# A change to a kernel

A Trainium2 kernel in raw Bass. Each change is traced through the code before it is run; then its result is given, and at the end why.

## The inputs

From the reference program:

~~~python
D_MODEL = 1024
BATCH = 1
SEQ = 256
DEPTH = 1
DEC_BATCH = 1
DEC_SEQ = 2048
PAST_LEN = 256
GRID_W = 64
N_HEADS_A = 8
HEAD_DIM = 64
W_A = N_HEADS_A * HEAD_DIM
W_B = 512
CONV_K = 31
CONV_PAD = CONV_K // 2
WIN_R_MAX = 8
WIN_C = 16
EPS = 1e-6
PROJ_SPLITS = (W_A, 2 * W_A, 3 * W_A, 4 * W_A, 4 * W_A + 2 * W_B, 4 * W_A + 3 * W_B)
D_IN = 4 * W_A + 3 * W_B + 2 * D_MODEL
kernel_name = "gated_natten_conformer_prefix_diffusion"
_drawn_inputs = setup_inputs
def setup_inputs(seed: int = 0) -> dict:
    key = jax.random.key(seed)
    ks = jax.random.split(key, 20)
    n = jax.random.normal
    f32 = jnp.float32
    return {
        "x_prompt": n(ks[0], (BATCH, SEQ, D_MODEL), f32),
        "x_sample": n(ks[1], (DEC_BATCH, DEC_SEQ, D_MODEL), f32),
        "cache_k": n(ks[2], (DEC_BATCH, DEPTH, PAST_LEN, N_HEADS_A, HEAD_DIM), f32),
        "cache_v": n(ks[3], (DEC_BATCH, DEPTH, PAST_LEN, N_HEADS_A, HEAD_DIM), f32),
        "c": n(ks[4], (DEC_BATCH, D_MODEL), f32),
        "c_ctx": n(ks[5], (D_MODEL,), f32),
        "rms_g": 1.0 + 0.1 * n(ks[6], (DEPTH, D_MODEL), f32),
        "w_ada": 0.5 * D_MODEL ** -0.5 * n(ks[7], (DEPTH, D_MODEL, 3 * D_MODEL), f32),
        "b_ada": 0.01 * n(ks[8], (DEPTH, 3 * D_MODEL), f32),
        "w_in": D_MODEL ** -0.5 * n(ks[9], (DEPTH, D_MODEL, D_IN), f32),
        "b_in": 0.01 * n(ks[10], (DEPTH, D_IN), f32),
        "rel_bias": 0.1 * n(ks[11], (DEPTH, N_HEADS_A, 2 * WIN_R_MAX - 1, 2 * WIN_C - 1), f32),
        "dw_w": CONV_K ** -0.5 * n(ks[12], (DEPTH, CONV_K, W_B), f32),
        "dw_b": 0.01 * n(ks[13], (DEPTH, W_B), f32),
        "ln_g": 1.0 + 0.1 * n(ks[14], (DEPTH, W_B), f32),
        "ln_b": 0.01 * n(ks[15], (DEPTH, W_B), f32),
        "w_proj_a": W_A ** -0.5 * n(ks[16], (DEPTH, W_A, D_MODEL), f32),
        "w_proj_b": W_B ** -0.5 * n(ks[17], (DEPTH, W_B, D_MODEL), f32),
        "w_out": D_MODEL ** -0.5 * n(ks[18], (DEPTH, D_MODEL, D_MODEL), f32),
        "final_g": 1.0 + 0.1 * n(ks[19], (D_MODEL,), f32),
    }
def setup_inputs(seed=0):
    import zlib
    import numpy as np
    out = dict(_drawn_inputs(seed))
    spreads = {}
    factors = {'cache_k': 8.0,
     'cache_v': 7.398,
     'b_ada': 4.474,
     'b_in': 6.309,
     'rel_bias': 64.0,
     'dw_b': 8.0,
     'ln_g': 7.644,
     'ln_b': 64.0}
    for name, (base, spread) in spreads.items():
        noise = np.random.default_rng([zlib.crc32(name.encode()), seed]).standard_normal(out[name].shape)
        drawn = base * np.exp(spread * noise) if base else spread * noise
        out[name] = __import__('jax').numpy.asarray(drawn.astype(out[name].dtype))
    for name, factor in factors.items():
        out[name] = (out[name] * factor).astype(out[name].dtype)
    return out
~~~

## The kernel

This version passes the check below. Parts that the changes do not touch are left out, as marked.

~~~python
from contextlib import ExitStack
import numpy as np
import concourse.bass as bass
from concourse import mybir
F32 = mybir.dt.float32
F32R = mybir.dt.float32r
BF16 = mybir.dt.bfloat16
ALU = mybir.AluOpType
ACT = mybir.ActivationFunctionType
AX_X = mybir.AxisListType.X
ds = bass.ds
P = 128
D = 1024
KC = D // P
LAT, CTX = 2048, 256
TOK = LAT + CTX
HEADS, DH = 8, 64
WA = WB = 512
TAPS, PAD = 31, 15
# ... lines 20 to 28 left out
R_BIN, R_DWB, R_LNG, R_LNB, R_RMS, R_BADA, R_C = 0, 44, 48, 52, 56, 64, 88
R_END = R_C + 2 * KC
CHUNKS = [(0, 512), (512, 512), (1024, 512), (1536, 512), (LAT, CTX)]
PREP = [0, 1, 2, 4, 3]
STEPS = [(c, k) for c in PREP for k in range(KC)]
TURNED_BY = list(range(4, 20)) + [21, 23, 24, 26, 28, 30, 31, 32] + list(range(33, 41))
GROUP_A = GROUP_B = None
HT_W = 8
UW = PAD + LAT + PAD + CTX + PAD
# ... lines 38 to 43 stand in the diff
    z = [("z", c + P * i) for c in (ZA0, ZB0) for i in range(4)]
    g = [("g", G0 + P * i) for i in range(16)]
    glu = [(("gate", GB0 + P * i), ("glu", GA0 + P * i)) for i in range(4)]
# ... lines 47 to 51 left out
def unit_list(blocks):
    units = [(blocks[n][0], n, c) for c in PREP[:4] for n in range(3)]
    units += [(blocks[n][0], n, 3) for n in range(3)]
    n = 3
    while n < len(blocks) - 3:
# ... lines 57 to 72 left out
def modulation(nc, io, cst, hT_hi, hT_lo):
# ... lines 74 to 126 left out
    taps_at, at = {}, 0
# ... lines 128 to 150 left out
    io.gate = nc.dram_tensor("gate_rows_dram", (2, D), F32, kind="Internal").ap()
    io.q_hi, io.q_lo = (nc.dram_tensor(f"q_{h}_rows", (WA, TOK), F32, kind="Internal").ap() for h in ("hi", "lo"))
    io.k_hi, io.k_lo = (nc.dram_tensor(f"k_{h}_rows", (WA, KW), F32, kind="Internal").ap() for h in ("hi", "lo"))
    io.mem = mem = nc.sbuf_base - 2 * KC * HT_W * 4 - 4 * D
    used = [0]
    def put(name, shape, dtype=F32, at=None):
        size = int(np.prod(shape[1:])) * 4
        if at is None:
            at = used[0]
            used[0] = (at + size + 31) // 32 * 32
        return nc.alloc_sbuf_tensor_at(name, shape, dtype, offset=mem + at), at
    io.stack = ctx = ExitStack()
    sem = lambda n: ctx.enter_context(nc.semaphore(n))
    h_hi, h_lo, hi_at, lo_at = {}, {}, {}, {}
    for c, (_, w) in enumerate(CHUNKS):
        h_hi[c], hi_at[c] = put(f"h_hi{c}", [P, KC, w], F32R)
        h_lo[c], lo_at[c] = put(f"h_lo{c}", [P, KC, w], F32R)
    w_hi, _ = put("w_hi", [P, 3, KC, P], F32R)
    w_lo, _ = put("w_lo", [P, 3, KC, P], F32R)
    raw, _ = put("w_raw", [P, 2, KC, P])
    ostg, out_at = put("out_stage", [P, 3, 512])
    ohi, _ = put("out_hi", [P, 3, 512], F32R, at=out_at)
    hf, hf_at = put("h_f32", [P, 3, 512])
    olo, _ = put("out_lo", [P, 3, 512], F32R, at=hf_at)
    silu_c, _ = put("silu_c", [P, 2 * KC])
    ssum, _ = put("ssum", [P, 18])
    tmp, _ = put("rms_tmp", [P, 4])
    rstd, _ = put("rstd", [P, 18])
    half, _ = put("minus_half", [P, 4])
    scale1, _ = put("scale1", [P, KC, 2], at=out_at + 1024)
    bias1, _ = put("scale_bias1", [P, KC], at=out_at + 1024 + 64)
    ones, _ = put("ones_col", [P, 1])
    u_buf, u_at = put("glu_out", [P, UW])
    acc, acc_at = put("conv_acc", [P, 2, 776])
    vbias, _ = put("v_bias", [P, WA])
    square = nc.alloc_sbuf_tensor_at("square", [P, D], BF16, offset=mem + u_at + 16384)
    rows, _ = put("param_rows", [P, P], at=out_at)
    c_rows, _ = put("cond_rows", [2 * KC, P], at=out_at + 512)
    taps, _ = put("tap_rows", [P, P], at=out_at + 1536)
# ... lines 190 to 196 stand in the diff
    gacc, _ = put("gate_acc", [P, 2, 256], at=acc_at)
    grow, _ = put("gate_row", [1, 2, 256], at=acc_at + 2048)
    gbias, _ = put("gate_bias", [1, 2, 256], at=acc_at + 4096)
# ... lines 200 to 209 stand in the diff
    half_set, ones_set, sq_done, rms_done, xn_done = sem("half_set"), sem("ones_set"), sem("sq_done"), sem("rms_done"), sem("xn_done")
    tr_done, hf_done, hi_done, lo_done = sem("tr_done"), sem("hf_done"), sem("h_hi_done"), sem("h_lo_done")
    w_in, w_hid, w_lod = [sem("w_in0"), sem("w_in1")], sem("w_hi_done"), sem("w_lo_done")
    mm, ev_act, ev_dve = sem("unit_mm"), sem("evac_act"), sem("evac_dve")
    out_d, conv_d = [sem(f"out_dma{s}") for s in range(3)], [sem("conv_dma0"), sem("conv_dma1")]
    u_pad, tap_done = sem("u_pad"), sem("tap_done")
    gacc_done, gmm_done, grow_done, grow_out = sem("gate_acc_done"), sem("gate_mm"), sem("gate_row_done"), sem("gate_row_out")
    gchain = sem("gate_chain")
    low_d, ck_in, full_done = [sem(f"low_dma{s}") for s in range(3)], sem("ck_in"), sem("k_full")
# ... lines 219 to 231 left out
    def load_w(sp, n):
        if n >= 2:
            sp.wait_ge(w_lod, n - 1)
        col = blocks[n][1]
        sp.dma_start(raw[:, n % 2], io.w_in[:, col:col + P].rearrange("(c p) n -> p c n", p=P)).then_inc(w_in[n % 2], 16)
# ... lines 237 to 244 stand in the diff
                sp.dma_start(wada[i][:, h], io.w_ada[:, col:col + 256].rearrange("(c p) n -> p c n", p=P)
                             ).then_inc(ada_in[i], 16)
        def load_gate(g):
# ... lines 248 to 252 left out
            sp.dma_start(wgate[:], io.w_ada[:, col:col + 256].rearrange("(c p) n -> p c n", p=P)).then_inc(gate_in, 16)
            sp.dma_start(gbias[:, g % 2], io.b_ada[col:col + 256].unsqueeze(0)).then_inc(gb_in[g % 2], 16)
        def store_gate(g):
            sp.wait_ge(grow_done, g + 1)
            sp.dma_start(io.gate[:, 256 * g:256 * g + 256].unsqueeze(0), grow[:]).then_inc(grow_out, 16)
        for r, a in ((0, io.c_ctx), (KC, io.c)):
# ... lines 259 to 270 stand in the diff
        pad3 = table_pad[:].rearrange("h (r c) -> h r c", c=BW_C)
        sp.dma_start(pad3[:, 4:19, 8:39], io.rel_bias).then_inc(tab_in, 16)
        load_w(sp, 3)
        sp.wait_ge(tr_done, 8)
        load_x(2)
        load_x(3)
        sp.wait_ge(tab_in, 16)
        for c in range(QC):
            sp.dma_start(io.table[:, c], table_pad[:, QC - 1 - c:QC - 1 - c + ST]).then_inc(tab_out, 16)
        load_w(sp, 4)
        sp.wait_ge(tr_done, 16)
        load_x(4)
        for u, (kind, n, c) in enumerate(units):
            if u in stores:
                s = slot_of[u]
                wait_evicted(sp, u)
                if kind in split_kinds:
                    row = blocks[n][1] - (Q0 if kind == "q" else K0)
                    at, w = (TOK, CTX) if kind == "ck" else CHUNKS[c]
# ... lines 290 to 312 left out
            if (n, c) == (2, 3):
                sp.wait_ge(tr_done, len(STEPS))
                load_gate(0)
                sp.dma_start(vbias[:], io.b_in[V0:V0 + WA].partition_broadcast(P)).then_inc(vb_in, 16)
# ... lines 317 to 325 left out
            for b, w in conv_stores.get(u, ()):
                j = 3 * b + w
                sp.wait_ge(tap_done, TAPS * (j + 1))
# ... lines 329 to 346 left out
    def za_stored(sp):
        for s in range(3):
            sp.wait_ge(out_d[s], za_out[s])
    def front_pool(pool):
# ... lines 351 to 360 stand in the diff
            pool.tensor_scalar(tmp[:, 0:w], ssum[:, t], 1.0 / D, EPS, ALU.mult, ALU.add).then_inc(rms_done, 1)
            pool.wait_ge(rms_done, 2 * j + 1)
            pool.tensor_tensor(rstd[:, t], tmp[:, 0:w], half[:, 0:w], ALU.pow).then_inc(rms_done, 1)
    def front_act(act, first_exponents):
        for r, a, n in ((R_BIN, io.b_in, 44), (R_DWB, io.dw_b, 4), (R_LNG, io.ln_g, 4), (R_LNB, io.ln_b, 4),
                        (R_RMS, io.rms_g, 8), (R_BADA, io.b_ada, 24)):
            act.dma_start(rows[r:r + n, :], a.rearrange("(r p) -> r p", p=P)).then_inc(rows_in, 16)
# ... lines 368 to 377 stand in the diff
                               accum_out=ssum[:, 4 * c + t:4 * c + t + 1]).then_inc(sq_done, 1)
                sq[0] += 1
        def high(n):
# ... lines 381 to 384 left out
            act.activation(w_hi[:, n % 3], raw[:, n % 2], ACT.Copy, scale=scale).then_inc(w_hid, 1)
        def modulate(s):
            c, k = STEPS[s]
            w, g = CHUNKS[c][1], 0 if c == 4 else 1
            if s < KC and s % 2 == 0:
                act.wait_ge(mod_done, 3 * (s // 2) + 3)
            act.wait_ge(tr_done, s + 1)
            if s >= 3:
                act.wait_ge(lo_done, s - 2)
            act.activation(hf[:, s % 3, 0:w], psX[:, s % 3, 0:w], ACT.Identity,
                           bias=cst.shift[:, k, g:g + 1], scale=cst.scale[:, k, g:g + 1]).then_inc(hf_done, 1)
        def evict(u):
# ... lines 397 to 400 left out
            w = CTX if kind in ("sk", "ck") else CHUNKS[c][1]
            func = {"z": ACT.Silu, "g": ACT.Sigmoid, "gate": ACT.Sigmoid}.get(kind, ACT.Identity)
            act.wait_ge(mm, u + 1)
            if kind == "gate":
# ... lines 405 to 410 left out
                act.activation(hf[:, i % 3, 0:w], ps[:, u % 4, 0:w], func, bias=bias_of(kind, col)).then_inc(ev_act, 1)
# ... lines 412 to 415 left out
            src = ps[:, u % 4, 0:w]
            if kind == "ck":
                act.activation(ohi[:, s, 0:w], src, ACT.Copy).then_inc(ev_act, 1)
            elif kind == "sk":
                act.activation(ostg[:, s, 0:w], src, ACT.Copy).then_inc(ev_act, 1)
            elif kind == "q" and c < 4:
                act.activation(grouped(ohi[:, s]), tile_order(src), func, bias=bias_of(kind, col)).then_inc(ev_act, 1)
            elif kind in ("q", "k"):
                if kind == "k" and c == 4:
                    act.activation(ostg[:, s, CTX:2 * CTX], src, func, bias=bias_of(kind, col)).then_inc(full_done, 1)
# ... lines 426 to 442 stand in the diff
            if i == 8:
                squares(2)
            if i == 15:
                squares(4)
            if i == 18:
                squares(3)
# ... lines 449 to 452 left out
        for u in range(12, len(units)):
            if u == len(units) - 2:
                first_exponents()
            evict(u)
            for n in done_after.get(u, ()):
# ... lines 458 to 471 stand in the diff
        dve.tensor_copy(cst.taps[:], ps_taps).then_inc(cols_out, 1)
# ... lines 473 to 482 stand in the diff
            dve.wait_ge(w_hid, n + 1)
            scale = -DH ** -0.5 if blocks[n][0] == "q" else 1.0
            dve.scalar_tensor_tensor(w_lo[:, n % 3], raw[:, n % 2], scale, w_hi[:, n % 3].bitcast(F32), ALU.mult,
                                     ALU.subtract).then_inc(w_lod, 1)
        def coefficients(i):
            dve.wait_ge(ada_mm, i + 1)
            if i == 0:
                dve.wait_ge(cols_out, 4)
            k = slice(2 * i, 2 * i + 2)
            wide = lambda a: a.unsqueeze(2).to_broadcast([P, 2, 2])
            dve.tensor_tensor(scale1[:, k], ps_ada[i % 2][:, 1], wide(bias1[:, k]), ALU.add
                              ).then_inc(mod_done, 1)
            dve.tensor_tensor(cst.shift[:, k], ps_ada[i % 2][:, 0],
                              wide(cst.cols[:, R_BADA + 2 * i:R_BADA + 2 * i + 2]), ALU.add).then_inc(mod_done, 1)
            dve.wait_ge(mod_done, 3 * i + 1)
            dve.tensor_tensor(cst.scale[:, k], scale1[:, k], wide(cst.cols[:, R_RMS + 2 * i:R_RMS + 2 * i + 2]),
                              ALU.mult).then_inc(mod_done, 1)
        def split(s):
            c, k = STEPS[s]
            w = CHUNKS[c][1]
            dve.wait_ge(hf_done, s + 1)
            if c == 4 and k == 0:
                dve.wait_ge(tab_out, 16 * QC)
            dve.tensor_copy(h_hi[c][:, k], hf[:, s % 3, 0:w]).then_inc(hi_done, 1)
            dve.wait_ge(hi_done, s + 1)
# ... lines 508 to 540 stand in the diff
            if g:
                dve.wait_ge(gmm_done, g)
            for kc in range(KC):
                for e in range(2):
                    by = silu_c[:, e * KC + kc:e * KC + kc + 1]
                    if kc == 0:
                        op = dve.tensor_scalar(gacc[:, e], wgate[:, kc], by, None, ALU.mult)
                    else:
                        dve.wait_ge(gchain, 14 * g + 2 * (kc - 1) + e + 1)
                        op = dve.scalar_tensor_tensor(gacc[:, e], wgate[:, kc], by, gacc[:, e], ALU.mult, ALU.add)
                    op.then_inc(gchain if kc < KC - 1 else gacc_done, 1)
        def gate_bias(g):
            dve.wait_ge(gmm_done, g + 1)
            dve.wait_ge(gb_in[g % 2], 16 * (g // 2) + 16)
            if g:
                dve.wait_ge(grow_out, 16 * g)
            dve.tensor_tensor(grow[:], psG[0:1].rearrange("p (e n) -> p e n", e=2),
                              gbias[:, g % 2].unsqueeze(1).to_broadcast([1, 2, 256]), ALU.add).then_inc(grow_done, 1)
        for u in range(12, len(units)):
            kind, n, c = units[u]
            col = blocks[n][1]
            if kind == "v":
                if n == 7 and c == 0:
                    dve.wait_ge(vb_in, 16)
# ... lines 565 to 569 left out
                dve.tensor_tensor(ostg[:, s, 256 * (c % 2):256 * (c % 2) + 256], ps[:, u % 4, 0:256],
                                  vbias[:, vcol], ALU.add).then_inc(ev_dve, 1)
# ... lines 572 to 589 left out
            if kind == "glu":
# ... lines 591 to 593 left out
                if c == 0 and b:
                    dve.wait_ge(tap_done, 3 * TAPS * b)
# ... lines 596 to 599 left out
                dve.scalar_tensor_tensor(u_buf[:, at:at + w], ps[:, u % 4, 0:w], cst.cols[:, col // P:col // P + 1],
                                         hf[:, sigs[u] % 3, 0:w], ALU.add, ALU.mult).then_inc(ev_dve, 1)
# ... lines 602 to 616 left out
            if u in taps_at:
                b, first, count = taps_at[u]
                for i in range(first, first + count):
                    w, k = divmod(i, TAPS)
                    j = 3 * b + w
                    src, dst = u_buf[:, CW * w + k:CW * w + k + CW], acc[:, j % 2, 0:CW]
                    tap = cst.taps[:, 4 * k + b:4 * k + b + 1]
                    if i == 0:
                        dve.wait_ge(ev_dve, on_dve[glu_last[b]])
                    if k == 0:
# ... lines 627 to 630 left out
                        op = dve.tensor_scalar(dst, src, tap, cst.cols[:, R_DWB + b:R_DWB + b + 1], ALU.mult, ALU.add)
                    else:
                        dve.wait_ge(tap_done, TAPS * j + k)
                        op = dve.scalar_tensor_tensor(dst, src, tap, dst, ALU.mult, ALU.add)
                    op.then_inc(tap_done, 1)
    def front_pe(pe, first_scores):
# ... lines 637 to 659 stand in the diff
            if k == 0:
                pe.wait_ge(xn_done, sum(CHUNKS[e][1] // P for e in PREP[:PREP.index(c) + 1]))
            if s >= 3:
                pe.wait_ge(hf_done, s - 2)
            for t in range(CHUNKS[c][1] // P):
                tr = pe.transpose(psX[:, s % 3, P * t:P * t + P], xs[c][:, t, P * k:P * k + P], cst.ident[:])
            tr.then_inc(tr_done, 1)
# ... lines 667 to 672 left out
        def products(u, k):
            kind, n, c = units[u]
            s = n % 3
            first, last = k == 0, k == KC - 1
            if kind == "v":
                e, at = (4, P * c - LAT) if P * c >= LAT else (c // 4, P * (c % 4))
                tok = slice(at, at + P)
                out = ps[:, u % 4, 0:256].rearrange("p (b n) -> p b n", b=2)
                pair = slice(s, s + 2)
                pe.matmul(out, h_hi[e][:, k, tok], w_hi[:, pair, k], start=first, stop=False)
                pe.matmul(out, h_hi[e][:, k, tok], w_lo[:, pair, k], start=False, stop=False)
                op = pe.matmul(out, h_lo[e][:, k, tok], w_hi[:, pair, k], start=False, stop=last)
            else:
                out = ps[:, u % 4, 0:CHUNKS[c][1]]
                pe.matmul(out, w_hi[:, s, k], h_hi[c][:, k], start=first, stop=False)
                pe.matmul(out, w_hi[:, s, k], h_lo[c][:, k], start=False, stop=False)
                op = pe.matmul(out, w_lo[:, s, k], h_hi[c][:, k], start=False, stop=last)
            if last:
                op.then_inc(mm, 1)
        def turn_keys(u):
# ... lines 693 to 697 left out
                pe.wait_ge(full_done, row // P + 1)
            for t in range(2):
# ... lines 700 to 732 stand in the diff
            gates_due[u + 3] = g
        for u in range(12, len(units)):
# ... lines 735 to 742 left out
            if u in gates_due:
# ... lines 744 to 748 left out
                if g:
                    pe.wait_ge(grow_done, g)
# ... lines 751 to 757 stand in the diff
def project(nc, io, cst, hT_hi, hT_lo, group, g, xn):
    return
QR, QC = 8, 16
BANDS = [(0, 12, 0), (4, 16, 1), (12, 16, 1), (20, 12, 2)]
SETS = [(0, 24, 0), (8, 32, 1), (24, 32, 1), (40, 24, 2)]
# ... lines 763 to 779 left out
def window_masks():
# ... lines 781 to 787 left out
    for (kc0, w, ct), b in zip(SETS, range(4)):
        c = QC * b + q % QC
        lo = np.clip(c - WIN_C // 2, 0, GRID - WIN_C)[:, None]
        kc = kc0 + np.arange(w)[None]
        cm[ct, :, :w] = np.where((kc >= lo) & (kc < lo + WIN_C), 0, MASKED)
    return rm, cm
def attend(nc, io, cst):
    ctx = io.stack
    sem = lambda n: ctx.enter_context(nc.semaphore(n))
    used = [0]
    def put(name, shape, dtype=F32):
        at = used[0]
        used[0] = (at + int(np.prod(shape[1:])) * 4 + 31) // 32 * 32
        return nc.alloc_sbuf_tensor_at(name, shape, dtype, offset=io.mem + at)
# ... lines 802 to 811 left out
    io.scores_at = used[0]
# ... lines 813 to 817 left out
    io.attn_end, io.room = 181280, nc.sbuf_top - io.mem
# ... lines 819 to 823 left out
    qk_in, v_in, win_in = [sem("qk_in0"), sem("qk_in1")], [sem("v_in0"), sem("v_in1")], sem("win_in")
    mask_in, z_in, zero_set = sem("mask_in"), [sem("z_in0"), sem("z_in1")], sem("zero_set")
    col_done, tab_done = sem("cols_done"), sem("tables_done")
    s_mm, red, exp_done = sem("scores_mm"), sem("minima"), sem("exp_done")
    tr_done, pt_dve, pt_act, pv_done, z_scaled = (sem("probs_turned"), sem("pt_dve"), sem("pt_act"), sem("pv_done"),
                                                  sem("z_scaled"))
    inv_done, wide_done, y_done, y_out = sem("inv_done"), sem("inv_spread"), sem("y_done"), [sem("y_out0"), sem("y_out1")]
# ... lines 831 to 834 left out
    def keys_of(buf, n, i):
        if i >= LT:
            return None, buf[n % 2][:, LAT:TOK]
        kr0, nr, _ = BANDS[i // 4]
        kc0, w, _ = SETS[i % 4]
# ... lines 840 to 859 left out
        for half in range(0 if BODY[m][1] < LT else 1, 2):
# ... lines 861 to 867 left out
    def wait_copied(pe, user):
        m, half = user
        pe.wait_ge((pt_dve, pt_act)[half], m + 1)
# ... lines 871 to 873 left out
    def y_rows(n, half, part):
        rows = slice(DH * n, DH * n + DH)
        if part == 2:
            return rows, slice(LAT + P * half, LAT + P * half + P), slice(LAT // 2, LAT // 2 + P)
        at = LAT // 2 * part + 512 * half
        return rows, slice(at, at + 512), slice(512 * part, 512 * part + 512)
    def store_y(sp, n, part):
        sp.wait_ge(y_done, PPH * n + Y_PARTS[part][1])
        for half in range(2):
            rows, tok, at = y_rows(n, half, part)
            sp.dma_start(io.ya[rows, tok], y_sb[DH * half:DH * half + DH, n % 2, at]).then_inc(y_out[n % 2], 16)
# ... lines 885 to 889 left out
    io.wait_bank, io.store_last_y, io.wait_y_stored, io.wait_ln_bank = wait_bank, store_last_y, wait_y_stored, wait_ln_bank
# ... lines 891 to 901 left out
    def _(sp):
        def load_qk(n):
            if n >= 2:
                sp.wait_ge(s_mm, TPH * (n - 1))
            u, rows = n % 2, slice(DH * n, DH * n + DH)
# ... lines 907 to 935 left out
        def load_z(n):
            if n >= 2:
                sp.wait_ge(y_done, PPH * (n - 1))
            for half in range(2):
                for part in range(3):
                    rows, tok, at = y_rows(n, half, part)
# ... lines 942 to 973 left out
    def _(pe):
# ... lines 975 to 989 left out
        def turn_probs(m):
# ... lines 991 to 1009 left out
            rest = half_of(1)
# ... lines 1011 to 1020 left out
        def weigh_values(k):
# ... lines 1022 to 1032 left out
            for j in range(max(len(b) for b in both)):
                for e in range(2):
                    if j < len(both[e]):
                        rows, slot, v = both[e][j]
                        last = j == len(both[e]) - 1
# ... lines 1038 to 1054 left out
    def _(dve):
# ... lines 1056 to 1121 left out
    def _(act):
# ... lines 1123 to 1133 left out
        def copy_rest(m):
# ... lines 1135 to 1139 left out
            first = 0 if nb else 1
            act.activation(pT[:, m % 4, 3 + first:6], ps_t[TURN_BANK[m, 1]][:, first:3], ACT.Copy).then_inc(pt_act, 1)
        def spread(k):
# ... lines 1143 to 1145 left out
            act.activation(inv_wide[:, k % 2], inv[:, k % 2].unsqueeze(2).to_broadcast([P, 2, DH]), ACT.Copy).then_inc(wide_done, 1)
# ... lines 1147 to 1160 left out
    def _(pool):
# ... lines 1162 to 1209 left out
XR = 5
# ... lines 1211 to 1214 left out
def tail(nc, io, cst):
    T = Tail()
    ctx = io.stack
    sem = lambda n: ctx.enter_context(nc.semaphore(n))
    size = lambda shape: (int(np.prod(shape[1:])) * 4 + 31) // 32 * 32
    def at(name, shape, where, dtype=F32):
# ... lines 1221 to 1232 left out
    for c, (_, w) in enumerate(MC):
# ... lines 1234 to 1240 left out
    half = at("ln_half", [P, 1], stats + 192)
# ... lines 1242 to 1252 left out
    for h, where in enumerate((X_AT, X_AT + 16384, X_AT + 16384, 32768, 0, 0)):
        kind, dtype = (("hi", F32R), ("lo", F32R), ("raw", F32))[h % 3]
        (wo_hi, wo_lo, wo_raw)[h % 3][h // 3] = at(f"wo{h // 3}_{kind}", [P, KC, 512], where, dtype)
# ... lines 1256 to 1260 left out
    x_t = [at(f"x_out{i}", [P, D], w) for i, w in enumerate((65536, g_at + 4096, g_at + 8192, g_at, g_at + 12288))]
    square = nc.alloc_sbuf_tensor_at("z_square", [P, 512], BF16, offset=io.mem + ln_at + 16384)
    ssum, tot, var, rs = (at(n, s, ln_at + 16384 + 1024 + 160 * i) for i, (n, s) in enumerate((
        ("z_ssum", [P, NTOK, 2]), ("z_total", [P, NTOK]), ("z_var", [P, NTOK]), ("z_rstd", [P, NTOK]))))
    fg, gate_bc = at("final_g", [P, D], F0 + 16384), at("gate_rows", [P, 2, D], F0 + 16384 + 4096)
# ... lines 1266 to 1272 stand in the diff
    n_done, t_back, lin_done, act_done, yb_done, yb_hid, yb_lod = (sem(n) for n in (
        "ln_n", "ln_back", "ln_lin", "ln_act", "yb_done", "yb_hid", "yb_lod"))
    g_in, mm, g_done, m_done, m_hid, m_lod = ([sem(f"g_in{i}") for i in range(3)], sem("proj_mm"), sem("gated"),
                                              sem("m_done"), sem("m_hid"), sem("m_lod"))
    m_out = [sem(f"m_out{i}") for i in range(MR)]
    mo_hid, mo_lod = sem("mo_hid"), sem("mo_lod")
    wo_hid, wo_lod = sem("wo_hid"), sem("wo_lod")
    x_in, const_in, act_pair = [sem(f"xo_in{i}") for i in range(XR)], sem("const_in"), sem("act_pair")
    mm2, sc_done, z_done, sq_done, r_done, fin_done = (sem(n) for n in ("out_mm", "scaled", "z_done", "z_sq", "z_rs", "y_fin"))
    y_out = [sem(f"yo{i}") for i in range(XR)]
# ... lines 1283 to 1298 left out
        src = io.proj[ZB0:ZB0 + WB, 256 * e:256 * e + 256]
        sp.dma_start(zb_pair[e][:], src.rearrange("(b p) t -> p b t", p=P)).then_inc(zb0_in, 16)
    def load_wp(sp):
        for o in range(8):
            for j, src in enumerate((io.w_proj_a, io.w_proj_b)):
                sp.dma_start(wp_raw[:, o, 4 * j:4 * j + 4], src[:, P * o:P * o + P]
                             .rearrange("(k p) n -> p k n", p=P)).then_inc(weights_in[o], 16)
    def load_ya(sp, c):
        col, w = MC[c]
        sp.dma_start(y_raw[c][:, 0:4], io.ya[:, col:col + w].rearrange("(k p) t -> p k t", p=P)).then_inc(rows_in[c], 16)
# ... lines 1309 to 1311 left out
        src = io.conv[:, P * lt:P * lt + P].rearrange("(b p) t -> p b t", p=P)
# ... lines 1313 to 1315 left out
        src = io.proj[ZB0:ZB0 + WB, P * lt:P * lt + P].rearrange("(b p) t -> p b t", p=P)
# ... lines 1317 to 1330 left out
    def load_mo(sp, c):
# ... lines 1332 to 1334 left out
        sp.dma_start(mo_raw[c][:], io.m[:, col:col + w].rearrange("(k p) t -> p k t", p=P)).then_inc(rows_in[c], 16)
    def load_wo(sp, p):
        sp.dma_start(wo_raw[p // 4][:, :, P * (p % 4):P * (p % 4) + P], io.w_out[:, P * p:P * p + P]
                     .rearrange("(k p) n -> p k n", p=P)).then_inc(weights_in[p], 16)
# ... lines 1339 to 1342 left out
    def load_x(sp, p):
        if p >= XR:
            sp.wait_ge(y_out[p % XR], 16 * (p // XR))
        sp.dma_start(x_t[p % XR][:], rows_of(p, True)).then_inc(x_in[p % XR], 16)
    def tail_sync(sp):
# ... lines 1348 to 1354 left out
        for og in range(40):
            c, o = divmod(og, 8)
            s = 2 * o + 1
            if c:
                for i, (lt, _, _) in enumerate(turns(c)):
                    if i >= 2:
                        _, a, b = turns(c)[i - 2]
# ... lines 1362 to 1445 left out
    def tail_pe(pe):
        for n, (c, o, branch) in enumerate(M_UNITS):
# ... lines 1448 to 1452 left out
            if c == 0:
                pe.wait_ge(wp_lod, o + 1)
# ... lines 1455 to 1459 left out
            for k in range(4):
# ... lines 1461 to 1463 left out
                last = pe.matmul(out, wp_lo[:, o, kk], y_hi[c][:, kk], start=False, stop=(k == 3))
            last.then_inc(mm, 1)
# ... lines 1466 to 1471 left out
        for i, (p, h) in enumerate(OUT_UNITS):
# ... lines 1473 to 1486 left out
            for k in range(KC):
# ... lines 1488 to 1491 left out
                last = pe.matmul(out, mo_lo[c][:, k, tok:tok + P], wo_hi[h][:, k], start=False, stop=(k == KC - 1))
            last.then_inc(mm2, 1)
# ... lines 1494 to 1501 left out
    def back(act, lt):
# ... lines 1503 to 1505 left out
        for b in range(4):
            src = ln_bank(lt, True)[:, P * b:P * b + P]
            dst = cv_pair[lt // 2][:, b, P * (lt % 2):P * (lt % 2) + P] if lt < 4 else act_sb[:, lt % 2, b]
            op = act.activation(dst, src, ACT.Identity if lt < 4 else ACT.Silu, bias=cst.cols[:, R_LNB + b:R_LNB + b + 1],
                                scale=cst.cols[:, R_LNG + b:R_LNG + b + 1])
        op.then_inc(lin_done if lt < 4 else act_done, 1)
    def silu_pair(act, e):
        act.wait_ge(lin_done, 2 * e + 2)
        act.activation(cv_pair[e][:], cv_pair[e][:], ACT.Silu).then_inc(act_pair, 1)
    def yb_parts(lt):
        c = TILE_CHUNK[lt]
        if lt < 4:
            return cv_pair[lt // 2][:], c, slice(0, 256)
        tok = P * (lt - first_tile(c))
        return act_sb[:, lt % 2], c, slice(tok, tok + P)
    def yb_high(act, lt):
        src, c, tok = yb_parts(lt)
        act.wait_ge(yb_done, yb_count(lt))
        act.activation(y_hi[c][:, 4:8, tok], src, ACT.Copy).then_inc(yb_hid, 1)
    def ya_high(act, c, j):
# ... lines 1526 to 1535 stand in the diff
        return i // 2 + 2 if i >= 4 and i % 2 == 0 and i // 2 + 2 < NTOK else None
    def mo_part(p):
        t = OUT_TILES[p]
        c = TILE_CHUNK[t]
        return c, slice(P * (t - first_tile(c)), P * (t - first_tile(c)) + P)
    def mo_high(act, p):
        c, tok = mo_part(p)
        act.wait_ge(rows_in[c], 32)
# ... lines 1544 to 1547 left out
        act.activation(mo_hi[c][:, :, tok], mo_raw[c][:, :, tok], ACT.Copy).then_inc(mo_hid, 1)
    WP_AT = [4, 6, 7, 9, 10, 12, 14, 15]
    WO_AT = [3, 5, 6, 7, 10, 12, 13, 14]
    def tail_act(act):
        for n, (c, o, branch) in enumerate(M_UNITS):
# ... lines 1553 to 1555 left out
            if c == 4 and branch:
                act.wait_ge(m_done, 32 + o + 1)
                act.activation(mo_hi[4][:, o], m_raw[:, o % MR], ACT.Copy).then_inc(m_hid, 1)
# ... lines 1559 to 1589 left out
        src, c, tok = yb_parts(lt)
# ... lines 1591 to 1600 left out
        src, c, tok = yb_parts(lt)
# ... lines 1602 to 1607 left out
    def wp_low(dve, o):
        dve.wait_ge(wp_hid, o + 1)
        dve.tensor_tensor(wp_lo[:, o], wp_raw[:, o], wp_hi[:, o].bitcast(F32), ALU.subtract).then_inc(wp_lod, 1)
# ... lines 1611 to 1756 left out
    io.proj = nc.dram_tensor("proj", (D_IN, TOK), F32, kind="Internal").ap()
    io.v = nc.dram_tensor("v_tokens", (TOK, WA), F32, kind="Internal").ap()
    io.conv = nc.dram_tensor("conv", (WB, TOK), F32, kind="Internal").ap()
    io.ya = nc.dram_tensor("ya", (WA, TOK), F32, kind="Internal").ap()
    io.m = nc.dram_tensor("merged", (D, TOK), F32, kind="Internal").ap()
    io.table = nc.dram_tensor("shifted_bias", (HEADS, QC, ST), F32, kind="Internal").ap()
    cst = Arrays()
    with ExitStack() as ctx:
        sb = lambda n, s, d=F32: ctx.enter_context(nc.sbuf_tensor(n, s, d))
        cst.ident = sb("ident", [P, P])
        cst.cols = sb("param_cols", [P, R_C])
        cst.taps = sb("taps", [P, 4 * TAPS])
        cst.qbias = sb("q_bias", [P, 4])
        cst.shift, cst.scale = sb("shift", [P, KC, 2]), sb("scale", [P, KC, 2])
        cst.gate = sb("gate_rows_2", [2, D])
# ... lines 1772 to 1785 left out
    arrays, io = {}, Arrays()
# ... lines 1787 to 1807 left out
~~~

## The check

Each version is built for the chip and then run in the instruction-level simulator with its race detector on. The run must end, and the outputs must be finite and agree with the reference within bounds. A version can fail by a data race, a semaphore race, a deadlock, NaN or inf, wrong values, a read of memory that it has not written, or a refusal by the build. The simulator fills memory that was never written with NaN and refuses most reads of bytes that still belong to an earlier tile. The race detector takes semaphore waits and drains, with what follows from them, as order. Queue order serves between TensorE's matmuls and transposes, except in the row-tile case below; on another engine it does not order a compute instruction's write after an earlier compute instruction's read, whatever the distance. It also counts as data races, when nothing orders them, two engines on one PSUM bank and 32-partition quadrant, reads included; two matmuls from different row tiles of one tiling mode into one bank and quadrant; and two Pool instructions in which different Q7 cores both read or both write the same 16 partitions, the cores being counted from each operand's start partition. A wait on an engine's compute instruction covers its earlier compute instructions. Most reads of SBUF or PSUM bytes last written under another tensor's name are refused, padding included.

## Change 1, to the kernel above

~~~diff
--- before.py
+++ after.py
@@ -38,6 +38,7 @@
 OW = LAT + PAD + CTX
 CW = OW // 3
 CONV_QUOTA = 4
+RMS = [(0, 0, 4), (1, 0, 2), (1, 2, 2), (2, 0, 4), (4, 0, 2), (3, 0, 4)]
 def block_list():
     q, k = [("q", Q0 + P * i) for i in range(4)], [("k", K0 + P * i) for i in range(4)]
     v = [("v", V0 + P * i) for i in range(4)]
@@ -190,7 +191,9 @@
     x_at = {0: hi_at[3], 1: lo_at[3], 2: hi_at[3], 4: lo_at[3], 3: u_at}
     xs = {c: put(f"x_rows{c}", [P, CHUNKS[c][1] // P, D], at=x_at[c])[0] for c in PREP}
     wada = [put(f"w_ada{i}", [P, 2, KC, 256], at=a)[0] for i, a in enumerate((hi_at[2], lo_at[2], hi_at[1], lo_at[1]))]
-    ada_row, _ = put("ada_row", [2, 2, 512], at=out_at + 2048)
+    ada_row, _ = put("ada_row", [P, 2, 512], at=out_at + 2048)
+    silu_wide, _ = put("silu_wide", [P, KC, 32], at=u_at)
+    fold, _ = put("fold_rows", [P, 2], at=u_at + 1024)
     table_pad, _ = put("table_pad", [HEADS, BT], at=hi_at[4])
     wgate, _ = put("w_gate", [P, KC, 256], at=u_at)
     ck, _ = put("cache_keys", [P, 2, WA], at=u_at)
@@ -200,10 +203,11 @@
     io.banks = banks = ctx.enter_context(nc.psum_tensor("banks", [P, 8, 512], F32))
     ps, psG, psX = banks[:, 0:4], banks[:, 4], banks[:, 5:8]
     ps_rows, ps_taps, ps_c = psX[:, 0, 0:R_C], psX[:, 1, 0:4 * TAPS], psX[:, 2, 0:2 * KC]
-    ps_sum = [ps[0:2, 3, 0:512], psG[0:2, 0:512]]
+    ps_sum = [ps[:, 3, 0:512], psG[:, 0:512]]
     ps_ada = [a.rearrange("p (h m g) -> p h m g", m=2, g=2) for a in (ps[:, 3, 0:8], psG[:, 0:8])]
     ident_in, rows_in, c_in, x_in = sem("ident_in"), sem("rows_in"), sem("c_in"), [sem(f"x_in{c}") for c in range(5)]
-    ada_in, gate_in, gb_in, vb_in = [sem(f"ada_in{i}") for i in range(4)], sem("gate_in"), [sem("gate_bias_in0"), sem("gate_bias_in1")], sem("vb_in")
+    x_half_in = sem("x_half_in")
+    ada_in, gate_in, gb_in, vb_in = [sem(f"weights_in{i}") for i in range(8)], sem("gate_in"), [sem("gate_bias_in0"), sem("gate_bias_in1")], sem("vb_in")
     tab_zero, tab_in, tab_out = sem("tab_zero"), sem("tab_in"), sem("tab_out")
     turned, cols_out, silu_done, ada_mm, mod_done = sem("turned"), sem("cols_out"), sem("silu_done"), sem("ada_turned"), sem("mod_done")
     ada_sum, ada_out = sem("ada_sum"), sem("ada_out")
@@ -237,8 +241,12 @@
     def front_sync(sp, load_first):
         def load_x(c):
             at, w = CHUNKS[c]
-            src = io.x_prompt if c == 4 else io.x_sample[at:at + w]
-            sp.dma_start(xs[c][:], src.rearrange("(t p) d -> p t d", p=P)).then_inc(x_in[c], 16)
+            src = (io.x_prompt if c == 4 else io.x_sample[at:at + w]).rearrange("(t p) d -> p t d", p=P)
+            if c == 1:
+                sp.dma_start(xs[c][:, 0:2], src[:, 0:2]).then_inc(x_half_in, 16)
+                sp.dma_start(xs[c][:, 2:4], src[:, 2:4]).then_inc(x_in[c], 16)
+            else:
+                sp.dma_start(xs[c][:], src).then_inc(x_in[c], 16)
         def load_ada(i):
             for h in range(2):
                 col = h * D + 256 * i
@@ -259,12 +267,12 @@
             sp.dma_start(c_rows[r:r + KC, :], a.rearrange("(r p) -> r p", p=P)).then_inc(c_in, 16)
         sp.dma_start(cst.ident[:], io.ident).then_inc(ident_in, 16)
         load_ada(0)
+        load_x(0)
         load_ada(1)
-        load_x(0)
+        load_w(sp, 0)
         load_ada(2)
-        load_w(sp, 0)
+        load_w(sp, 1)
         load_ada(3)
-        load_w(sp, 1)
         load_w(sp, 2)
         load_x(1)
         sp.wait_ge(tab_zero, 1)
@@ -351,10 +359,9 @@
         pool.memset(half[:], -0.5).then_inc(half_set, 1)
         pool.wait_ge(half_set, 1)
         tiles = 0
-        for j, c in enumerate(PREP):
-            w = CHUNKS[c][1] // P
+        for j, (c, first, w) in enumerate(RMS):
             tiles += w
-            t = slice(4 * c, 4 * c + w)
+            t = slice(4 * c + first, 4 * c + first + w)
             pool.wait_ge(sq_done, tiles)
             if j:
                 pool.wait_ge(rms_done, 2 * j)
@@ -368,10 +375,17 @@
         act.dma_start(taps[0:4 * TAPS, :], io.dw_w.rearrange("k (b p) -> (k b) p", p=P)).then_inc(rows_in, 16)
         act.wait_ge(turned, 1)
         act.activation(silu_c[:], ps_c, ACT.Silu).then_inc(silu_done, 1)
+        act.wait_ge(silu_done, 2)
+        act.activation(silu_wide[:, :, 0:2], ps_c.rearrange("p (g k) -> p k g", g=2), ACT.Silu).then_inc(silu_done, 1)
         sq = [0]
-        def squares(c):
-            act.wait_ge(x_in[c], 16)
-            for t in range(CHUNKS[c][1] // P):
+        def row_of(i):
+            act.wait_ge(ada_sum, i + 1)
+            if i >= 2:
+                act.wait_ge(ada_mm, i - 1)
+            act.activation(ada_row[:, i % 2], ps_sum[i % 2], ACT.Copy).then_inc(ada_out, 1)
+        def squares(c, half=None):
+            act.wait_ge(x_half_in if half == 0 else x_in[c], 16)
+            for t in range(CHUNKS[c][1] // P) if half is None else range(2 * half, 2 * half + 2):
                 if sq[0]:
                     act.wait_ge(sq_done, sq[0])
                 act.activation(square[:], xs[c][:, t], ACT.Square,
@@ -426,17 +440,26 @@
                 act.activation(ohi[:, s, 0:w], src, func, bias=bias_of(kind, col)).then_inc(ev_act, 1)
             else:
                 act.activation(ostg[:, s, 0:w], src, func, bias=bias_of(kind, col)).then_inc(ev_act, 1)
+        row_of(0)
         squares(0)
         high(0)
-        for s in range(3):
+        row_of(1)
+        for s in range(4):
             modulate(s)
         high(1)
+        row_of(2)
+        modulate(4)
+        modulate(5)
+        row_of(3)
         high(2)
-        modulate(3)
-        modulate(4)
-        squares(1)
-        s = 5
+        modulate(6)
+        squares(1, 0)
+        modulate(7)
+        squares(1, 1)
+        s = KC
         for i, upto in enumerate(TURNED_BY):
+            if i < KC - 1:
+                continue
             while s < upto:
                 modulate(s)
                 s += 1
@@ -458,14 +481,11 @@
                 if n + 3 < nb:
                     high(n + 3)
     def front_dve(dve):
+        dve.memset(silu_wide[:], 0.0).then_inc(silu_done, 1)
         dve.memset(table_pad[:], 0.0).then_inc(tab_zero, 1)
         dve.memset(ones[:], 1.0).then_inc(ones_set, 1)
-        def row_of(i):
-            dve.wait_ge(ada_sum, i + 1)
-            if i >= 2:
-                dve.wait_ge(ada_mm, i - 1)
-            dve.tensor_copy(ada_row[:, i % 2], ps_sum[i % 2]).then_inc(ada_out, 1)
-        row_of(0)
+        dve.wait_ge(ident_in, 16)
+        dve.tensor_reduce(fold[:], cst.ident[:].rearrange("p (g c) -> p c g", g=4)[:, 0:2], AX_X, ALU.add).then_inc(silu_done, 1)
         dve.wait_ge(turned, 2)
         dve.tensor_copy(cst.cols[:, 0:R_C], ps_rows).then_inc(cols_out, 1)
         dve.wait_ge(turned, 3)
@@ -473,10 +493,10 @@
         dve.wait_ge(cols_out, 2)
         dve.tensor_scalar(cst.qbias[:], cst.cols[:, 0:4], -DH ** -0.5, None, ALU.mult).then_inc(cols_out, 1)
         dve.tensor_scalar(bias1[:], cst.cols[:, R_BADA + KC:R_BADA + 2 * KC], 1.0, None, ALU.add).then_inc(cols_out, 1)
-        def normalize(c):
-            j = PREP.index(c)
+        def normalize(j):
+            c, first, n = RMS[j]
             dve.wait_ge(rms_done, 2 * j + 2)
-            for t in range(CHUNKS[c][1] // P):
+            for t in range(first, first + n):
                 dve.tensor_scalar(xs[c][:, t], xs[c][:, t], rstd[:, 4 * c + t:4 * c + t + 1], None, ALU.mult
                                   ).then_inc(xn_done, 1)
         def low(n):
@@ -508,33 +528,34 @@
             dve.tensor_tensor(h_lo[c][:, k], hf[:, s % 3, 0:w], h_hi[c][:, k].bitcast(F32), ALU.subtract
                               ).then_inc(lo_done, 1)
         coefficients(0)
-        row_of(1)
+        normalize(0)
+        low(0)
         coefficients(1)
-        normalize(0)
-        row_of(2)
+        for s in range(4):
+            split(s)
+        low(1)
         coefficients(2)
-        low(0)
-        for s in range(3):
-            split(s)
-        row_of(3)
-        low(1)
+        split(4)
+        split(5)
+        coefficients(3)
         low(2)
-        split(3)
-        split(4)
-        coefficients(3)
-        s = 5
+        split(6)
+        split(7)
+        normalize(1)
+        normalize(2)
+        s = KC
         for i, upto in enumerate(TURNED_BY):
+            if i < KC - 1:
+                continue
             while s < upto:
                 split(s)
                 s += 1
-            if i == 2:
-                normalize(1)
             if i == 10:
-                normalize(2)
+                normalize(3)
             if i == 16:
                 normalize(4)
             if i == 19:
-                normalize(3)
+                normalize(5)
         pending = []
         def gate_products(g):
             dve.wait_ge(gate_in, 16 * g + 16)
@@ -637,23 +658,22 @@
         pe.wait_ge(ident_in, 16)
         pe.wait_ge(c_in, 32)
         pe.transpose(ps_c, c_rows[:], cst.ident[0:2 * KC, 0:2 * KC]).then_inc(turned, 1)
-        pe.wait_ge(silu_done, 1)
-        sc = silu_c[:].rearrange("p (g k) -> p k g", g=2)
-        def ada_products(i, kcs):
-            if kcs[0] == 0:
-                pe.wait_ge(ada_in[i], 32)
-                if i >= 2:
-                    pe.wait_ge(mod_done, 3 * (i - 1))
-            for kc in kcs:
-                last = pe.matmul(ps_sum[i % 2], sc[:, kc], wada[i][:, :, kc], start=(kc == 0), stop=(kc == KC - 1))
-            if kcs[-1] == KC - 1:
-                last.then_inc(ada_sum, 1)
+        pe.wait_ge(silu_done, 4)
+        def ada_products(i):
+            pe.wait_ge(ada_in[i], 32)
+            if i >= 2:
+                pe.wait_ge(mod_done, 3 * (i - 1))
+            for r in range(KC // 4):
+                for g in range(4):
+                    last = pe.matmul(ps_sum[i % 2][32 * g:32 * g + 32], silu_wide[:, 4 * r + g], wada[i][:, :, 4 * r + g],
+                                     start=(r == 0), stop=(r == KC // 4 - 1))
+            last.then_inc(ada_sum, 1)
         def turn_row(i):
             pe.wait_ge(ada_out, i + 1)
             for h in range(2):
                 for m in range(2):
                     at = 256 * h + P * m
-                    last = pe.transpose(ps_ada[i % 2][:, h, m], ada_row[:, i % 2, at:at + P], cst.ident[0:2, 0:2])
+                    last = pe.matmul(ps_ada[i % 2][:, h, m], ada_row[:, i % 2, at:at + P], fold[:], start=True, stop=True)
             last.then_inc(ada_mm, 1)
         def turn(s):
             c, k = STEPS[s]
@@ -700,33 +720,56 @@
                 src = ck[:, t, row:row + P] if kind == "ck" else ostg[:, full_of[n], CTX + P * t:CTX + P * t + P]
                 tr = pe.transpose(ps[:, u % 4, P * t:P * t + P], src, cst.ident[:])
             tr.then_inc(mm, 1)
-        first, rest = range(4), range(4, KC)
-        ada_products(0, range(KC))
-        pe.wait_ge(rows_in, 16 * 7)
-        pe.transpose(ps_rows, rows[0:R_C, :], cst.ident[0:R_C, 0:R_C]).then_inc(turned, 1)
-        pe.transpose(ps_taps, taps[0:4 * TAPS, :], cst.ident[0:4 * TAPS, 0:4 * TAPS]).then_inc(turned, 1)
-        for i in (1, 2, 3):
-            ada_products(i, first)
-            turn_row(i - 1)
-            if i == 3:
-                pe.wait_ge(cols_out, 2)
-                for s in range(3):
-                    turn(s)
-            ada_products(i, rest)
-        s = 3
-        for i, upto in enumerate(TURNED_BY):
-            if i == 1:
-                turn_row(3)
-            while s < upto:
-                turn(s)
-                s += 1
+        def step(i, which):
             pe.wait_ge(lo_done, i + 1)
-            for u in range(3 * (i // KC), 3 * (i // KC) + 3):
-                if i == 0:
+            for u in which:
+                if i < KC:
                     pe.wait_ge(w_lod, units[u][1] + 1)
                 elif i % KC == 0:
                     open_unit(u)
                 products(u, i % KC)
+        ada_products(0)
+        pe.wait_ge(rows_in, 16 * 7)
+        pe.transpose(ps_rows, rows[0:R_C, :], cst.ident[0:R_C, 0:R_C]).then_inc(turned, 1)
+        pe.transpose(ps_taps, taps[0:4 * TAPS, :], cst.ident[0:4 * TAPS, 0:4 * TAPS]).then_inc(turned, 1)
+        turn_row(0)
+        pe.wait_ge(cols_out, 2)
+        ada_products(1)
+        for s in range(3):
+            turn(s)
+        turn_row(1)
+        step(0, [0])
+        turn(3)
+        step(1, [0])
+        turn(4)
+        step(2, [0])
+        turn(5)
+        step(3, [0])
+        ada_products(2)
+        for s in range(4):
+            step(s, [1])
+        turn_row(2)
+        ada_products(3)
+        turn(6)
+        step(4, [0, 1])
+        turn(7)
+        step(5, [0, 1])
+        turn_row(3)
+        for s in range(6):
+            step(s, [2])
+        step(6, [0, 1, 2])
+        step(7, [0, 1])
+        s = KC
+        for i, upto in enumerate(TURNED_BY):
+            if i < KC - 1:
+                continue
+            while s < upto:
+                turn(s)
+                s += 1
+            if i == KC - 1:
+                step(i, [2])
+            else:
+                step(i, range(3 * (i // KC), 3 * (i // KC) + 3))
         pe.wait_ge(lo_done, len(STEPS))
         gates_due = {}
         for u, g in gate_at.items():
@@ -751,7 +794,7 @@
                 pe.matmul(psG[0:1], ones[:], gacc[:].rearrange("p e n -> p (e n)"), start=True, stop=True
                           ).then_inc(gmm_done, 1)
     io.front = (front_sync, front_pool, front_act, front_dve, front_pe)
-    io.za_stored = za_stored
+    io.za_stored, io.weights_in = za_stored, ada_in
     io.front_stored, io.qkv_stored, io.unit_mm, io.units_of_part = (
         front_stored, qkv_stored, mm, [spot(nb - 1, c) + 1 for c in range(4)])
     io.ev_act, io.ev_dve, io.all_units, io.all_act, io.all_dve = ev_act, ev_dve, len(units), n_act, n_dve
@@ -1266,7 +1309,7 @@
     half2 = at("z_half", [P, 1], stats + 224)
     assert stats + 256 <= io.room and 65536 + 4096 <= ln_at
     cv0_in, cv_in, zb0_in, zb_in = sem("cv0_in"), [sem("cv_in0"), sem("cv_in1")], sem("zb0_in"), [sem("zb_in0"), sem("zb_in1")]
-    weights_in, wp_hid, wp_lod = [sem(f"weights_in{o}") for o in range(8)], sem("wp_hid"), sem("wp_lod")
+    weights_in, wp_hid, wp_lod = io.weights_in, sem("wp_hid"), sem("wp_lod")
     rows_in, ya_hid, ya_lod = [sem(f"rows_in{c}") for c in range(5)], sem("ya_hid"), sem("ya_lod")
     half_set, t_in, bn_done, mv_done, rs_done, sh_done = (sem(n) for n in (
         "half_set_t", "ln_t_in", "ln_bn", "ln_mv", "ln_rs", "ln_sh"))
@@ -1526,10 +1569,10 @@
         act.wait_ge(rows_in[c], 16)
         act.activation(y_hi[c][:, 2 * j:2 * j + 2], y_raw[c][:, 2 * j:2 * j + 2], ACT.Copy).then_inc(ya_hid, 1)
     def wp_high(act, o):
-        act.wait_ge(weights_in[o], 32)
+        act.wait_ge(weights_in[o], 32 + (32 if o < 4 else 0))
         act.activation(wp_hi[:, o], wp_raw[:, o], ACT.Copy).then_inc(wp_hid, 1)
     def wo_high(act, p):
-        act.wait_ge(weights_in[p], 48)
+        act.wait_ge(weights_in[p], 48 + (32 if p < 4 else 0))
         col = slice(P * (p % 4), P * (p % 4) + P)
         act.activation(wo_hi[p // 4][:, :, col], wo_raw[p // 4][:, :, col], ACT.Copy).then_inc(wo_hid, 1)
     def tile_at(i):
~~~

### Trace

1. Hunks in order.
- `RMS` adds six (chunk, first, count) groups.
- `ada_row` grows to [P,2,512]. `silu_wide` [P,8,32] goes at `u_at` and `fold` [P,2] at `u_at + 1024`.
- `ps_sum` becomes full-height views of bank 3 and bank 4. `x_half_in` is new, and `ada_in` becomes eight `weights_in` semaphores.
- `load_x(1)` is split in two and the sync loads are reordered.
- Pool loops over `RMS`. ACT gains a wide Silu, `row_of`, `squares(c, half)` and a new opening order.
- DVE gains a memset and a reduce, loses `row_of`, and `normalize` goes by group.
- PE: `ada_products` runs on four column groups, `turn_row` is a matmul with `fold`, and `step` opens the first chunk.
- Tail: `weights_in` is reused with thresholds raised by 32 for indices below 4.

2. Sizes of the new tensors. `ada_row` takes 2·512·4 = 4096 bytes from `out_at + 2048`, ending at 6144. `out_stage` is 3·512·4 = 6144 bytes, so it fits. `taps` covers 1536 to 2048, below it. `silu_wide` covers `u_at` to `u_at + 1024`, and `fold` the next 8 bytes. The same base holds `xs[3]`, since `x_at` has `3: u_at`, and that tensor takes 4·1024·4 = 16384 bytes. Its load must therefore come after the last read of both new tensors. Step 8 follows that.

3. Is the arithmetic of the modulation right? `silu_wide[:, :, 0:2]` gets Silu of `ps_c` as (k, g), and the other 30 columns are zero from the memset. Group g accumulates kc = g and kc = 4 + g into partitions 32g to 32g+31, with `start=(r == 0)` and `stop=(r == 1)`. Per the Trainium skill's PSUM page, the first matmul of a group clears bits only in the bank and quadrants it writes, so four open groups in four quadrants of one bank do not disturb each other. All 128 rows are written, so copying them into `ada_row` reads nothing stale. `fold[p, c]` sums `ident[p, 32g + c]` over g, giving 1 where p mod 32 = c. The matmul in `turn_row` thus sums the four partial rows for each condition. The values are right.

4. Bank reuse. `turn_row(0)` overwrites bank 3 only after `ada_out` ≥ 1, when `row_of(0)` has copied the sums. `ada_products(2)` waits `mod_done` ≥ 3, when `coefficients(0)` has read bank 3; `ada_products(3)` waits for 6 on bank 4. `row_of(2)` waits `ada_mm` ≥ 1 before overwriting `ada_row[:, 0]`. Units 0 to 2 use banks 0 to 2. Nothing collides here.

5. `silu_done` has four increments: DVE memset, DVE reduce, ACT `silu_c`, ACT wide Silu. PE waits for all 4. ACT's `act.wait_ge(silu_done, 2)` can see memset plus `silu_c`, or memset plus reduce. So which increments meet it is not fixed. Every pair available at that point contains the memset, because DVE's reduce follows its memset, so the zeroing precedes the write at `silu_wide[:, :, 0:2]` either way. The data are safe; whether the detector objects to the ambiguous pair is a separate risk, since the reduce waits only on `ident_in` and is not ordered against `silu_c`.

6. Deadlock, run by hand.
- `row_of(0)` needs `ada_sum` 1; `turn_row(0)` follows. `coefficients(0)` needs `ada_mm` 1 and `cols_out` 4, all of which precede it.
- `squares(0)` feeds `normalize(0)`; `high(0)` feeds `low(0)`.
- PE turns 0 to 2, then `turn_row(1)` needs `row_of(1)`, which needs `ada_sum` 2, already issued. `coefficients(1)` then gives `mod_done` 6 for `modulate(2)`.
- `turn(3)` needs `hf_done` 1 and `step(3, [0])` needs `lo_done` 4; `modulate(3)` and `split(3)` come before `high(1)` and `low(1)`.
- `step(s, [1])` needs `w_lod` 2. `row_of(2)`, `turn_row(2)` and `coefficients(2)` then free `modulate(4)` and `modulate(5)`.
- `step(5, [0, 1])` needs `lo_done` 6, supplied by `split(5)`. `row_of(3)` needs `ada_sum` 4 and `ada_mm` 2, and `coefficients(3)` needs `turn_row(3)`. `low(2)` and `split(6)` follow.
No cycle appears.

7. RMS groups: cumulative tiles are 4, 6, 8, 12, 14, 18, matching the order squares(0), (1,0), (1,1), (2), (4), (3). Pool's `rms_done` reaches 2j + 2 for group j. PE's `xn_done` wait for chunk 1 is 8, given by groups 1 and 2. The half loads use separate semaphores. This agrees. In the tail, `weights_in[0..3]` carry 32 from `load_ada`, and the thresholds become 64 and 80, while indices 4 to 7 keep 32 and 48. These agree too.

8. When does the load of `xs[3]` start, and what still reads `u_at`? The sync queue has `sp.wait_ge(tr_done, 8)`, then `load_x(2)`, then `load_x(3)`; the printed body of `load_x` has no wait. `tr_done` reaches 8 at `turn(7)`. PE's order is `ada_products(3)`, `turn(6)`, `step(4, [0, 1])`, `turn(7)`, `step(5, [0, 1])`, `turn_row(3)`. The reads of `silu_wide` end in `ada_products(3)`, ahead of `turn(7)`, and a wait on `turn(7)` covers earlier PE work. Those reads are closed.

9. `turn_row(3)` is behind `turn(7)`, and its matmul reads `fold[:]` at `u_at + 1024`. The DMA of `xs[3]` writes `u_at` to `u_at + 16384` on all 128 partitions, across those 8 bytes. Could another wait order them? `load_w(sp, 3)` waits `w_lod` ≥ 2, met by `low(1)`, before `turn_row(3)`. `tab_zero` fires at the start. The wait on `tab_in` comes after both loads. `load_x(2)` supplies no wait either. Nothing makes SP wait for the fourth `ada_mm`, so the DMA write and the PE read are unordered. The old `turn_row` read `cst.ident`, which is why the threshold 8 had sufficed.

10. Could timing hide it? `load_x(2)` is ahead, and `turn_row(3)` waits only for `lo_done` 6, six matmuls and `row_of(3)`, so in practice the read may come first with right values. Between these two, however, the detector takes only semaphore waits and drains, with what follows from them, as order, and none joins them. If the load won, the sums would be garbage from `x_rows3`.

11. Weighing: the overlap of `load_x(3)` with `fold` is unordered on every schedule and printed in full. The ambiguous `silu_done` wait is earlier in time but harmless to data, and may or may not be reported as a semaphore race. The forecast is a data race in SBUF between the DMA into `x_rows3` and the `fold` read in `turn_row(3)`, with the semaphore wait as the second candidate.

Verdict before the run: it fails with a data race (chance of passing: 6 in 100).

### Result

The version failed with a semaphore race.

~~~text
SemaphoreRace: Activation (I-17068) waits for semaphore $126 silu_done >= 2, which can be met by DVE (I-13221) (incremented it to 1), DVE (I-13225) (incremented it to 2) and also by DVE (I-13221) (incremented it to 1), Activation (I-17066) (incremented it to 3): on hardware the wait may pass after either.
~~~

## Trying a fix

Step 5 found it: DVE I-13221 is the memset, I-13225 the reduce, I-17066 the silu_c write, I-17068 the wait for 2. It needs only the zeroing, covered by `tab_zero`, from a later DVE memset. Step 9's `fold` overlap needs SP to wait for `ada_mm` 4.

~~~diff
--- before.py
+++ after.py
@@ -282,4 +282,5 @@
         sp.wait_ge(tr_done, 8)
         load_x(2)
+        sp.wait_ge(ada_mm, 4)
         load_x(3)
         sp.wait_ge(tab_in, 16)
@@ -376,5 +377,5 @@
         act.wait_ge(turned, 1)
         act.activation(silu_c[:], ps_c, ACT.Silu).then_inc(silu_done, 1)
-        act.wait_ge(silu_done, 2)
+        act.wait_ge(tab_zero, 1)
         act.activation(silu_wide[:, :, 0:2], ps_c.rearrange("p (g k) -> p k g", g=2), ACT.Silu).then_inc(silu_done, 1)
         sq = [0]
~~~

`tab_zero` has one printed increment, behind the `silu_wide` memset on DVE, so one event meets the wait; PE still counts all four `silu_done` increments. The fourth `ada_mm` closes the `fold` reads before `load_x(3)`. `turn_row(3)` needs no load behind the new SP wait, so no cycle appears. No space or semaphore is added. The left-out lines and a fault that the first message hid are the remaining risk. Chance of passing: 84 in 100.

The patched version passed the check.

The run confirms that the patched version passes; it was not run on a chip. Both hunks ran together, so the `ada_mm` hunk is not proven alone, though it supplies the missing order. The patch cures the ambiguous wait. It adds slightly more order than needed: ACT's wide Silu now stands behind the `table_pad` memset too. The wait for the fourth `ada_mm` is not surplus, because `turn_row(3)` is the last reader of `fold`.

## Why change 1 failed

The rule is that of a wait for at least a count, where each increment adds 1 and the waiter does not already know the count reached: an increment that it did not count is safe only when ordered after the wait or after the increments that were counted. Here the wait counts the memset and one of the reduce and the first Silu, and the one left over is ordered neither after the other nor after the wait. Before the change `silu_done` had only ACT's one printed increment, and no wait asked for part of a larger total.

The trace in hindsight. Step 5 had the right place and the right ambiguity, then set it aside: "The data are safe; whether the detector objects to the ambiguous pair is a separate risk". The check's own text lists a semaphore race as a failure of its own beside a data race, with no exemption for harmless data. Counting the increments available to the wait, which step 5 did, was already the whole proof. Step 11 then called it one that "may or may not be reported", and ranked the later DMA overlap first although it placed this wait earlier in time.

Step 9's overlap is supported by the printed order, but the failing run does not report it. The patched version orders it, and since both hunks ran together its pass does not show that the check would have reported it. Step 10's remark that the PE read may come first in practice was not measured.

To carry over. When increments of one semaphore, each adding 1, are not all ordered among themselves, list for each partial-count wait whose count the waiter does not already know reached which sets of increments can reach the count; if more than one can, this check reports a semaphore race even where every set leaves the data safe.
